# A change to a kernel

A Trainium2 kernel in raw Bass for eight cores. Each change is traced through the code before it is run; then its result is given, and at the end why.

## The inputs

From the reference program:

~~~python
D_MODEL = 1024
BATCH = 16
SEQ = 2048
DEPTH = 2
CHUNK = 64
N_MIXERS = 2
N_A = (DEPTH + 1) // 2
N_B = DEPTH // 2
CONV_W = 3
CONV_GROUPS = 16
HG_EXPAND = 128
HG_HEADS = D_MODEL // HG_EXPAND
HG_DV = D_MODEL // HG_HEADS
MEM_LEN = 256
X_HEADS = 4
X_HEAD_DIM = D_MODEL // X_HEADS
D_FF = ((8 * D_MODEL // 3 + 255) // 256) * 256
EPS = 1e-6
kernel_name = "hybrid_shortconv_hgrn2_memxattn"
def setup_inputs(seed: int = 0) -> dict:
    key = jax.random.key(seed)
    ks = jax.random.split(key, 24)
    d = D_MODEL
    def w(k, shape, fan_in):
        return jax.random.normal(k, shape, jnp.float32) * fan_in ** -0.5
    def gain(k, shape):
        return 1.0 + 0.02 * jax.random.normal(k, shape, jnp.float32)
    return {
        "x": jax.random.normal(ks[0], (BATCH, SEQ, d), jnp.float32),
        "mem": jax.random.normal(ks[1], (BATCH, MEM_LEN, d), jnp.float32),
        "norm_mix": gain(ks[2], (DEPTH, d)),
        "conv_w_in": w(ks[3], (N_A, d, 3 * d), d),
        "conv_w": w(ks[4], (N_A, CONV_W, d), CONV_W),
        "conv_w_out": w(ks[5], (N_A, d, d), d),
        "hgrn_w_in": w(ks[6], (N_B, d, 4 * d), d),
        "hgrn_w_out": w(ks[7], (N_B, d, d), d),
        "hgrn_norm": gain(ks[8], (N_B, d)),
        "hgrn_lb": 0.5 * jax.random.normal(ks[9], (DEPTH, d), jnp.float32),
        "norm_xattn": gain(ks[10], (DEPTH, d)),
        "norm_mem": gain(ks[11], (DEPTH, d)),
        "xattn_w_q": w(ks[12], (DEPTH, d, d), d),
        "xattn_w_kv": w(ks[13], (DEPTH, d, 2 * d), d),
        "xattn_w_o": w(ks[14], (DEPTH, d, d), d),
        "norm_ffn": gain(ks[15], (DEPTH, d)),
        "ffn_w_in": w(ks[16], (DEPTH, d, 2 * D_FF), d),
        "ffn_w_out": w(ks[17], (DEPTH, D_FF, d), D_FF),
        "final_norm": gain(ks[18], (d,)),
    }
~~~

## The kernel

This version passes the check below. Parts that the changes do not touch are left out, as marked.

~~~python
import numpy as np
from contextlib import ExitStack
import concourse.bass as bass
import concourse.mybir as mybir
from concourse.bass_utils import run_bass_kernel_spmd
F32 = mybir.dt.float32
BF16 = mybir.dt.bfloat16
U16 = mybir.dt.uint16
ALU = mybir.AluOpType
AF = mybir.ActivationFunctionType
AX = mybir.AxisListType
D = 1024
# ... lines 13 to 15 left out
NSLOT = 4
FFN_GROUPS = ((0, 8), (8, 8), (16, 6))
# ... lines 18 to 24 left out
        self.at = {}
# ... lines 26 to 32 left out
    def inc(self, name, key, by=1):
        self.count[name] = self.count.get(name, 0) + by
        self.at[(name, key)] = self.count[name]
        return self.sem(name), by
# ... lines 37 to 47 left out
    def wait_ge(self, name, key):
        v = self.led.value(name, key)
        if v > self.seen.get(name, 0):
            self.seen[name] = v
            self.e.wait_ge(self.led.sem(name), v)
def ffn_pairs(gi):
    f0, nf = FFN_GROUPS[gi]
# ... lines 55 to 74 left out
        for gi, (f0, nf) in enumerate(FFN_GROUPS):
# ... lines 76 to 83 left out
        for (wn, li, turned, r0, nkc, c0, ncol, dc) in blocks:
# ... lines 85 to 87 left out
CST_NAMES = ["g_mix0", "g_xa0", "g_mem0", "g_ffn0", "g_mix1", "g_xa1", "g_mem1", "g_ffn1",
             "g_fin", "gn", "cw0", "cw1", "cw2", "lb0", "lb1"]
CST_OFF = {n: 8 * i for i, n in enumerate(CST_NAMES)}
# ... lines 91 to 108 left out
def make_steps(NSEQ, NT):
    steps = []
    def add(kind, s, l, info, *uses):
# ... lines 112 to 119 stand in the diff
    def hat(l, k, cb):
        add("hat", 0, l, (k, cb), ("wqT" if k == "k" else "wo", l, cb // 4))
# ... lines 122 to 151 stand in the diff
            for i, (m, f) in enumerate(((4, kv), (5, kv), (6, hat), (7, hat))):
# ... lines 153 to 213 stand in the diff
    steps = make_steps(NSEQ, NT)
    stream = []
    place = {}
# ... lines 217 to 229 left out
    xd = nc.dram_tensor("xT", [NSEQ, D, S], F32, kind="ExternalInput").ap()
    md = nc.dram_tensor("memT", [NSEQ, D, MEM], F32, kind="ExternalInput").ap()
    wpd = nc.dram_tensor("wp", [len(WEIGHTS), 128, 8 * 512], F32, kind="ExternalInput").ap()
    cstd = nc.dram_tensor("cst", [128, NCST], F32, kind="ExternalInput").ap()
    ctabd = nc.dram_tensor("ctab", [128, 256], F32, kind="ExternalInput").ap()
    od = nc.dram_tensor("outT", [NSEQ, D, S], F32, kind="ExternalOutput").ap()
    memd = nc.dram_tensor("memn1", [128, 8 * 512], BF16, kind="Internal").ap()
    hatd = nc.dram_tensor("hat", [2, 2, NSEQ, 2, 128, 8, 512], BF16, kind="Internal").ap()
    es = ExitStack()
    sb = lambda name, shape, dt: es.enter_context(nc.sbuf_tensor(name, shape, dt))
    xT = sb("xT_sb", [128, 8, S], F32)
# ... lines 241 to 247 stand in the diff
    maskb = sb("maskb", [128, 128], BF16)
    lbt = sb("lbt", [128, 32], F32)
    sml = sb("sml", [128, 48], F32)
    car = sb("car", [128, 16], F32)
    mid = sb("mid", [128, 8], F32)
    carry = sb("carry", [128, 4], F32)
    dl = sb("dl", [128, 8], F32)
    dco = sb("dco", [128, 16], F32)
    PS = es.enter_context(nc.psum_tensor("ps", [128, 8 * 512], F32))
    led = Ledger(nc, es, table)
    inc = led.inc
# ... lines 259 to 261 left out
    def wf(k0, n):
        return W[:, int(k0 * 256):int(k0 * 256) + n]
    def wb(k0, n):
        return W[:, int(k0 * 256):int(k0 * 256) + n // 2].bitcast(BF16)
    def cc(name, c):
        o = CST_OFF[name] + c
# ... lines 268 to 280 stand in the diff
        if l == 1 and c >= 8:
            return aT[:, 6 + (c - 8) // 4, ((c - 8) % 4) * 512:((c - 8) % 4) * 512 + 512]
        return wb(MEMN_AT[l], 4096)[:, c * 512 + m0:c * 512 + m0 + n]
    def memraw(c):
        return wf(8, 4096)[:, c * 512:(c + 1) * 512]
    def kvT(d, m0, n):
        return wb(8, 4096)[:, d * 512 + m0:d * 512 + m0 + n]
    def stage(l, n):
        return wb(16 + 4 * (n % STAGES[l]), 2048)
# ... lines 290 to 322 left out
        s, name, tt = key
# ... lines 324 to 330 left out
    def tensor_program(e):
        pe = Engine(e, led)
        ring = {"banks": list(range(8)), "n": 0, "freed": {}}
        def take(key, freed, b=None):
# ... lines 335 to 342 left out
        def piece(k):
            pe.wait_ge("slot%d" % (k % NSLOT), k)
            return slots[k % NSLOT]
        def norm_sums(key, b=None):
            ps = take(("nrm", key), ("nrm_ln", key), b)
            for c in range(8):
# ... lines 349 to 367 stand in the diff
            if l == 0:
                pe.wait_ge("nrm_h", ((0, "mem", 0, 0), 7))
            else:
                pe.wait_ge("mld", 0)
            ps = take(("pkv", l, kv, d), ("pkv%d" % (d % 2), (l, kv, d)))
            for kc in range(8):
                mm = e.matmul(ps, lhsT=slot[:, kc, j * 128:(j + 1) * 128], rhs=memn(l, kc), start=(kc == 0), stop=(kc == 7))
            mm.then_inc(*inc("pe_pkv", (l, kv, d)))
            return "pe_pkv", (l, kv, d)
        def fold(i, l, kv, cb):
            slot = piece(piece_no(i))
            c = cb % 4
            for h in range(4):
# ... lines 381 to 389 left out
                mm.then_inc(*inc("pe_hat", (l, kv, cb, h)))
            return "pe_hat", (l, kv, cb, 3)
        def out_tile(slot, s, l, name, p, nkc, tt):
            for mo in range(4):
                key = (s, l, name, p, tt, mo)
                ps = take(("out",) + key, ("o_x", key))
                for kc in range(nkc):
                    mm = e.matmul(ps, lhsT=slot[:, kc, mo * 128:(mo + 1) * 128], rhs=aT[:, kc, tsl(tt)],
                                  start=(kc == 0), stop=(kc == nkc - 1))
                mm.then_inc(*inc("pe_out", key))
        def out(i, s, l, info):
            name, p, nkc, tt = info
            slot = piece(piece_no(i))
            if name == "conv":
                pe.wait_ge("cv_a", (s, 7, tt))
            elif name == "xa":
                pe.wait_ge("sx_t", (s, l, 16 + 4 * tt + 3))
            else:
                pe.wait_ge("ff_a", (s, l, int(name[3:]), nkc - 1, tt))
            out_tile(slot, s, l, name, p, nkc, tt)
            return "pe_out", (s, l, name, p, tt, 3)
# ... lines 411 to 423 stand in the diff
            return "pe_ffn", (key, 1)
        def turn(s, l, i):
            key = (s, l, i)
            ps = take(("tp", key), ("sx_t", key)).bitcast(BF16)
            pe.wait_ge("sx_n", key)
            for q in range(4):
                mm = e.transpose(blk(ps, q), blk(expP[i % 8], q), identb[:])
            mm.then_inc(*inc("pe_tp", key))
        def scores(st, s, l):
# ... lines 433 to 445 stand in the diff
            led.ends[piece_no(st)] = ("pe_sc", (s, l, 15))
            led.ends[piece_no(st, 1)] = ("pe_sc", (s, l, 31))
        def turns(s, l):
            for i in range(27, 32):
                turn(s, l, i)
        def hgrn(k0, s):
            def project(j, sec, h):
                g, tt = j // 4, j % 4
                slot = piece(k0 + 2 * g + (0 if sec < 2 else 1))
# ... lines 455 to 465 stand in the diff
                        t0 = tt * 512 + (2 * h + x) * 128
                        for kc in range(8):
                            mm = e.matmul(ps[:, x * 256:(x + 1) * 256], lhsT=hT[:, kc, t0:t0 + 128], rhs=slot[:, kc, 256:512],
                                          start=(x == 0 and kc == 0), stop=(x == 1 and kc == 7))
                if h == 1:
                    mm.then_inc(*inc(name, (s, j)))
                    if tt == 3 and sec in (1, 3):
                        led.ends[k0 + 2 * g + sec // 2] = (name, (s, j))
# ... lines 474 to 480 left out
            def attend(n, h):
                ps = take(("A", s, n, h), ("d_m", (s, n, h)), 5 + h)
                pe.wait_ge("d_q", (s, n))
                for b in range(4):
                    c0 = (4 * h + b) * 128
                    mm = e.matmul(ps[:, b * 128 + 64:b * 128 + 128], lhsT=h_k2[:, c0:c0 + 128],
                                  rhs=h_q2[n % 2][:, c0 + 64:c0 + 128], start=(b == 0), stop=(b == 3))
                    if b == 0:
                        for x in range(4):
                            c1 = (4 * h + x) * 128
                            e.matmul(ps[0:64, x * 128:x * 128 + 64], lhsT=h_k2[:, c1:c1 + 64],
                                     rhs=h_q2[n % 2][:, c1:c1 + 64], start=False, stop=False)
                mm.then_inc(*inc("h_A", (s, n, h)))
# ... lines 494 to 507 left out
            def close(n):
# ... lines 509 to 518 left out
                        pe.wait_ge("p_Sd", (s, n, h, b))
                        mm = e.matmul(blk(ps, b), lhsT=blk(h_Sd, 4 * h + b), rhs=blk(h_q2[n % 2], 4 * h + b),
                                      start=False, stop=(b == 3))
# ... lines 522 to 540 stand in the diff
                    square_sums(j - 2)
                project(j, 3, 0)
                project(j, 3, 1)
# ... lines 544 to 551 left out
            attend(n, 0)
            attend(n, 1)
# ... lines 554 to 574 left out
        pe.wait_ge("setup", 0)
        for i, (kind, s, l, info, _) in enumerate(steps):
# ... lines 577 to 598 left out
    def scalar_program(e):
        act = Engine(e, led)
        chain = {}
        def norm_ready(key, c):
            s, name, tt = key
            if name == "mix0":
# ... lines 605 to 608 left out
            elif name == "mem":
                act.wait_ge("mem", 0)
            else:
                stage_of = {"xa0": (0, "conv"), "xa1": (1, "hgrn"), "ffn0": (0, "xa"), "ffn1": (1, "xa"),
# ... lines 613 to 636 stand in the diff
            e.activation(out=r, in_=r, func=AF.Exp, scale=-0.5).then_inc(*inc("nrm_r", key))
        state = {"conv": [], "ffn": []}
        def conv(s, m, tt):
            k = (s, m, tt)
            done = state["conv"]
            two = done[-2] if len(done) > 1 else None
            i = len(done) % 2
            done.append(k)
            vb, uz = vcar[i], wf(2 * i, 512)
            act.wait_ge("pe_conv", k + (2,))
            if two is not None:
                act.wait_ge("cv_a", two)
            e.activation(out=uz, in_=bank(bank_of(("conv",) + k + (2,))), func=AF.Copy).then_inc(*inc("cv_u", k))
            if tt > 0:
                act.wait_ge("cv_c", (s, m, tt - 1))
                e.activation(out=vb[:, 0:2], in_=car[:, 2 * m:2 * m + 2], func=AF.Copy).then_inc(*inc("cv_h", k))
            act.wait_ge("cv_v", k)
            e.activation(out=uz, in_=vb[:, 2:514], func=AF.Copy, scale=cc("cw2", m)).then_inc(*inc("cv_z2", k))
            if tt + 1 < NT:
                if tt > 0:
                    act.wait_ge("cv_h", k)
                e.activation(out=car[:, 2 * m:2 * m + 2], in_=vb[:, 512:514], func=AF.Copy).then_inc(*inc("cv_c", k))
# ... lines 659 to 662 left out
        def fold(l, kv, cb):
# ... lines 664 to 666 left out
            for h in (0, 2):
                act.wait_ge("pe_hat", (l, kv, cb, h))
                e.activation(out=hat_to(l, kv, n, h), in_=hat_from(l, kv, cb, h), func=AF.Copy,
                             scale=1.0 / 16.0 if kv == "k" else 1.0).then_inc(*inc("hat0", (l, kv, cb, h)))
        def ffn_in(s, l, info):
            gi, lc0, tt = info
            for l2 in range(2):
                key = (s, l, gi, lc0 + l2, tt)
                done = state["ffn"]
                act.wait_ge("pe_ffn", (key, 0))
                if len(done) >= 2:
                    act.wait_ge("ff_a", done[-2])
# ... lines 679 to 684 stand in the diff
                if i >= 8:
                    act.wait_ge("pe_tp", (s, l, i - 8))
                ps = bank(bank_of(("sc", key)))
                c0 = 6 * (i % 8)
                for hh in range(2):
# ... lines 690 to 697 stand in the diff
                if n >= 1:
                    act.wait_ge("d_k", (s, n - 1))
# ... lines 700 to 716 left out
            def logs(j):
                g = j // 4
                act.wait_ge("a_T", (s, j))
                for h in range(2):
                    c = 2 * g + h
                    last = e.activation(out=half(h_L, h), in_=half(hT_T, h), func=AF.Ln, scale=lbt[:, c:c + 1], bias=lbt[:, 8 + c:9 + c])
                last.then_inc(*inc("a_ln", (s, j)))
# ... lines 724 to 726 left out
            def roots(n):
# ... lines 728 to 730 left out
                e.activation(out=h_ri, in_=bank(4, 2), func=AF.Ln, bias=EPS, scale=1.0 / 128.0).then_inc(*inc("a_rl", (s, n)))
                act.wait_ge("a_rl", (s, n))
                e.activation(out=h_ri, in_=h_ri, func=AF.Exp, scale=-0.5).then_inc(*inc("a_r", (s, n)))
            def squares(n):
                act.wait_ge("h_O", (s, n))
                e.activation(out=h_o2, in_=bank(6, 2), func=AF.Square).then_inc(*inc("a_sq", (s, n)))
# ... lines 737 to 748 stand in the diff
                values(j)
                if j >= 1:
                    squares(j - 1)
            n = NU - 1
            exps(n)
# ... lines 754 to 768 stand in the diff
            elif kind == "kv":
                keys_values(l, *info)
# ... lines 771 to 779 stand in the diff
                scores(s, l)
            elif kind == "hgrn":
                hgrn(s)
    def vector_program(e):
        dve = Engine(e, led)
        def norm_apply(key, cs=range(8)):
            s, name, tt = key
            dst = xT if name == "fin" else hT
            dve.wait_ge("nrm_r", key)
            for c in cs:
                e.scalar_tensor_tensor(out=dst[:, c, tsl(tt)], in0=norm_src(key, c), scalar=cc(gname[name], c), in1=nrm_f(key),
                                       op0=ALU.mult, op1=ALU.mult).then_inc(*inc("nrm_h", (key, c)))
        def memory_apply(l, c0):
            key = (0, "mem", 0)
            dve.wait_ge("nrm_r", key)
            for c in range(c0, c0 + 4):
                e.scalar_tensor_tensor(out=memn(l, c + 8 * l), in0=memraw(c), scalar=cc("g_mem%d" % l, c), in1=nrm_f(key),
                                       op0=ALU.mult, op1=ALU.mult).then_inc(*inc("nrm_h", (key + (l,), c)))
        state = {"conv": []}
        def conv(s, m, tt):
            k = (s, m, tt)
            done = state["conv"]
            two = done[-2] if len(done) > 1 else None
            i = len(done) % 2
            done.append(k)
            vb, uz = vcar[i], wf(2 * i, 512)
            if two is not None:
                dve.wait_ge("cv_z2", two)
                if two[2] + 1 < NT:
                    dve.wait_ge("cv_c", two)
            if tt == 0:
                e.memset(vb[:, 0:2], 0.0).then_inc(*inc("cv_m", k))
            dve.wait_ge("pe_conv", k + (1,))
            dve.wait_ge("cv_u", k)
            e.tensor_tensor(out=vb[:, 2:514], in0=bank(bank_of(("conv",) + k + (1,))), in1=uz,
                            op=ALU.mult).then_inc(*inc("cv_v", k))
            dve.wait_ge("cv_z2", k)
            if tt == 0:
                dve.wait_ge("cv_m", k)
            else:
                dve.wait_ge("cv_h", k)
            e.scalar_tensor_tensor(out=uz, in0=vb[:, 1:513], scalar=cc("cw1", m), in1=uz, op0=ALU.mult,
                                   op1=ALU.add).then_inc(*inc("cv_z1", k))
            dve.wait_ge("cv_z1", k)
            e.scalar_tensor_tensor(out=uz, in0=vb[:, 0:512], scalar=cc("cw0", m), in1=uz, op0=ALU.mult,
                                   op1=ALU.add).then_inc(*inc("cv_z0", k))
            dve.wait_ge("cv_z0", k)
            dve.wait_ge("pe_conv", k + (0,))
            if s == 0 and m == 6:
                dve.wait_ge("mst", 0)
            e.tensor_tensor(out=aT[:, m, tsl(tt)], in0=bank(bank_of(("conv",) + k + (0,))), in1=uz,
                            op=ALU.mult).then_inc(*inc("cv_a", k))
# ... lines 832 to 835 left out
        def fold(l, kv, cb):
# ... lines 837 to 839 left out
            for h in (1, 3):
                dve.wait_ge("pe_hat", (l, kv, cb, h))
                e.tensor_scalar(out=hat_to(l, kv, n, h), in0=hat_from(l, kv, cb, h), scalar1=1.0 / 16.0 if kv == "k" else 1.0,
                                scalar2=None, op0=ALU.mult).then_inc(*inc("hat1", (l, kv, cb, h)))
        def add_tile(s, l, name, p, tt):
            for mo in range(4):
# ... lines 846 to 850 left out
                e.tensor_tensor(out=xT[:, ca, tsl(tt)], in0=bank(bank_of(("out",) + key)), in1=xT[:, ca, tsl(tt)],
                                op=ALU.add).then_inc(*inc("o_x", key))
        def ffn_in(s, l, info):
            gi, lc0, tt = info
            for l2 in range(2):
# ... lines 856 to 858 left out
                e.tensor_tensor(out=aT[:, lc0 + l2, tsl(tt)], in0=bank(bank_of(("ffn", key, 1))), in1=silu_buf[l2],
                                op=ALU.mult).then_inc(*inc("ff_a", key))
# ... lines 861 to 866 left out
        def scores(s, l):
# ... lines 868 to 874 left out
            def weigh(i):
                key = (s, l, i)
                c0 = 6 * (i % 8)
                dve.wait_ge("sx_e", key)
                e.reciprocal(out=sml[:, c0 + 4:c0 + 6], in_=sml[:, c0 + 2:c0 + 4]).then_inc(*inc("sx_r", key))
                dve.wait_ge("sx_r", key)
                for hh in range(2):
                    pr = expP[i % 8][:, hh * 256:(hh + 1) * 256]
                    last = e.tensor_scalar(out=pr, in0=pr, scalar1=sml[:, c0 + 4 + hh:c0 + 5 + hh], scalar2=None, op0=ALU.mult)
                last.then_inc(*inc("sx_n", key))
# ... lines 885 to 896 stand in the diff
        def hgrn(s):
            if s == 0:
                for n in range(12, 16):
                    dve.wait_ge("st%d" % (n % 4), (1, n))
            e.memset(wf(28, 512), 0.0).then_inc(*inc("d_z", s))
            mid4 = mid[:].rearrange("p (h b) -> p h b", h=2)
            dl4 = dl[:].rearrange("p (h b) -> p h b", h=2)
            def scan(j):
                tt = j % 4
                dve.wait_ge("a_ln", (s, j))
                for h in range(2):
                    last = e.tensor_tensor_scan(out=half(h_L, h), data0=onesw, data1=half(h_L, h), initial=0.0,
                                                op0=ALU.mult, op1=ALU.add)
                last.then_inc(*inc("d_sc", (s, j)))
# ... lines 911 to 919 left out
                e.tensor_tensor(out=carry[:, 2 * (j % 2):2 * (j % 2) + 2], in0=h_L[:, 511:1024:512], in1=mid4[:, :, 3], op=ALU.subtract).then_inc(*inc("d_car", (s, j)))
                dve.wait_ge("d_car", (s, j))
                L8 = h_L.rearrange("p (c t) -> p c t", c=8)
                e.tensor_tensor(out=L8, in0=L8, in1=mid[:].unsqueeze(2).to_broadcast([128, 8, 128]),
                                op=ALU.subtract).then_inc(*inc("d_an", (s, j)))
            def finish(n):
# ... lines 926 to 931 left out
                for h in range(2):
                    last = e.scalar_tensor_tensor(out=half(h_y, h), in0=bank(6 + h), scalar=cc("gn", 2 * g + h),
                                                  in1=aT[:, 2 * g + h, tsl(tt)], op0=ALU.mult, op1=ALU.mult)
                last.then_inc(*inc("d_y", (s, n)))
            def closing(n):
# ... lines 937 to 939 left out
                e.tensor_tensor(out=aT[:, 2 * g:2 * g + 2, tsl(tt)], in0=h_y.rearrange("p (h t) -> p h t", h=2),
                                in1=h_ri.rearrange("p (h t) -> p h t", h=2), op=ALU.mult).then_inc(*inc("d_f", (s, n)))
            def decay(n):
# ... lines 943 to 945 left out
                e.scalar_tensor_tensor(out=h_k2, in0=hT_T, scalar=1.0, in1=h_E, op0=ALU.subtract, op1=ALU.mult).then_inc(*inc("d_k", (s, n)))
                dve.wait_ge("a_eb", (s, n))
                dve.wait_ge("a_qs", (s, n))
                for h in range(2):
                    c = 2 * g + h
                    last = e.scalar_tensor_tensor(out=half(h_q2[n % 2], h), in0=half(h_qs, h), scalar=lbt[:, 16 + c:17 + c],
                                                  in1=half(h_L, h), op0=ALU.mult, op1=ALU.mult)
                last.then_inc(*inc("d_q", (s, n)))
# ... lines 954 to 965 left out
            def states(n):
# ... lines 967 to 969 left out
                for h in range(2):
                    dve.wait_ge("h_P", (s, n, h))
                    ps = bank(7 - h)
                    for b in range(4):
# ... lines 974 to 985 left out
                        e.scalar_tensor_tensor(out=u, in0=before, scalar=dco[:, dc:dc + 1], in1=blk(ps, b), op0=ALU.mult,
                                               op1=ALU.add).then_inc(*inc("d_U", (s, n, h, b)))
# ... lines 988 to 1014 left out
            norm_apply((s, "xa1", 0))
            closing(n)
            for tt in (2, 3):
                add_tile(s, 1, "hgrn", 0, tt)
# ... lines 1019 to 1037 stand in the diff
            elif kind == "kv":
                keys_values(l, *info)
            elif kind == "hat":
                fold(l, *info)
            elif kind == "memap":
# ... lines 1043 to 1048 stand in the diff
            elif kind == "ffn_in":
                ffn_in(s, l, info)
            elif kind == "scores":
                scores(s, l)
            elif kind == "turns":
                turns(s, l)
            elif kind == "hgrn":
                hgrn(s)
    def gpsimd_program(e):
        pool = Engine(e, led)
        state = {"issued": 0}
        def fetch(upto):
            while state["issued"] < min(upto, len(stream)):
                k = state["issued"]
                name = stream[k]
                slot = slots[k % NSLOT]
                if k >= NSLOT:
                    pool.wait_ge(*led.end_of(k - NSLOT))
                if name[0] in ("khat", "vhat"):
                    kv, l = name[0][0], name[2]
                    for x in range(STAGES[l]):
                        n = hat_no(kv, 8 - STAGES[l] + x)
                        pool.wait_ge("st%d" % (n % STAGES[l]), (l, n))
                    src = hatd[0 if kv == "k" else 1, name[2], name[1], name[3]]
                    dma = e.dma_start(out=slot[:], in_=src)
                elif name[0] == "cin":
                    src = wpd[WEIGHTS[name]].rearrange("p (a b) -> p a b", b=512)
                    dma = e.dma_start(out=slot[:, :, 0:384], in_=src[:, :, 0:384])
                else:
                    dma = e.dma_start(out=slot[:].rearrange("p a b -> p (a b)"), in_=wpd[WEIGHTS[name]])
                dma.then_inc(*inc("slot%d" % (k % NSLOT), k, 16))
                state["issued"] += 1
        def hgrn(k0, s):
            def decayed(n):
                tt = n % 4
                for b in range(4):
                    for h in range(2):
# ... lines 1086 to 1092 left out
                        e.tensor_scalar(out=blk(h_Sd, 4 * h + b), in0=blk(h_U, 4 * h + (b + 3) % 4), scalar1=dco[:, dc:dc + 1],
                                        scalar2=None, op0=ALU.mult).then_inc(*inc("p_Sd", (s, n, h, b)))
            for j in range(NU + 1):
                if j % 4 == 0:
# ... lines 1097 to 1104 stand in the diff
            for k in sorted(ends_at.get(i, [])):
                fetch(k + 1 + NSLOT)
    def sync_program(e):
        sp = Engine(e, led)
        def load_x(s, tt):
            for cp in range(4):
                e.dma_start(out=xT[:, 2 * cp:2 * cp + 2, tsl(tt)],
                            in_=xd[s, cp * 256:(cp + 1) * 256, tsl(tt)].rearrange("(c p) t -> p c t", p=128)).then_inc(*inc("xi%d_%d" % (tt, cp), s, 16))
        def store_hat(l, kv, cb):
            n = hat_no(kv, cb)
            sp.wait_ge("hat0", (l, kv, cb, 2))
            sp.wait_ge("hat1", (l, kv, cb, 3))
            st = "st%d" % (n % STAGES[l])
            if kv == "k":
                for s in range(NSEQ):
                    e.dma_start(out=hatd[0, l, s, :, :, cb, :].rearrange("g p m -> p g m"),
                                in_=stage(l, n)[:, s * 1024:(s + 1) * 1024].rearrange("p (g m) -> p g m", g=2)).then_inc(*inc(st, (l, n), 16))
            else:
                p, c = cb // 4, cb % 4
# ... lines 1124 to 1132 stand in the diff
        for kind, s, l, info, _ in steps:
            if kind == "memap" and (l, info) == (1, (4,)):
                sp.wait_ge("nrm_h", ((0, "mem", 0, 1), 7))
                e.dma_start(out=memd, in_=aT[:, 6:8, :].rearrange("p a t -> p (a t)")).then_inc(*inc("mst", 0, 16))
            elif kind == "hat":
                store_hat(l, *info)
            elif kind == "nsum" and s == 0 and info == ("ffn0", NT - 1):
                sp.wait_ge("mst", 0)
                sp.wait_ge("cv_a", (0, 7, NT - 1))
                e.dma_start(out=wb(MEMN_AT[1], 4096), in_=memd).then_inc(*inc("mld", 0, 16))
            elif kind == "nsum" and info == ("ffn1", NT - 1) and s + 1 < NSEQ:
                sp.wait_ge("nrm_h", ((s, "ffn1", NT - 1), 7))
                for tt in range(2):
                    e.dma_start(out=wf(16 * tt, 4096).rearrange("p (c t) -> p c t", c=8),
# ... lines 1147 to 1158 stand in the diff
            sp.wait_ge("out%d" % tt, (NSEQ - 1, 3))
    with nc.Block() as block:
# ... lines 1161 to 1167 left out
def build_program(S, NSEQ):
    _, counted = emit(None, S, NSEQ)
    return emit(counted, S, NSEQ)[0]
_CACHE = {}
def kernel(**inputs):
# ... lines 1173 to 1181 left out
    cst = pack_consts(inputs)
# ... lines 1183 to 1192 left out
~~~

## The check

Each version is built for the chip and then run in the instruction-level simulator with its race detector on. The run must end, and the outputs must be finite and agree with the reference within bounds. A version can fail by a data race, a semaphore race, a deadlock, NaN or inf, wrong values, a read of memory that it has not written, or a refusal by the build. The simulator fills memory that was never written with NaN and refuses most reads of bytes that still belong to an earlier tile.

## Change 1, to the kernel above

~~~diff
--- before.py
+++ after.py
@@ -112,8 +112,9 @@
         steps.append((kind, s, l, info, [(s, u) for u in uses]))
     def conv(s, m, tt):
         add("conv", s, 0, (m, tt), ("cin", m))
-    def norm(s, name, tt, l=0):
-        add("nsq", s, l, (name, tt))
+    def squares(s, l, name, tt, c0=0, c1=8):
+        add("nsq", s, l, (name, tt, c0, c1))
+    def sums(s, l, name, tt):
         add("nsum", s, l, (name, tt))
     def kv(l, k, d):
         add("kv", 0, l, (k, d), ("w" + k, l, d // 4))
@@ -122,30 +123,50 @@
     def out(s, l, name, p, nkc, tt):
         w = {"conv": ("cout", p), "xa": ("vhat", s, l, p)}.get(name) or ("fo", l, int(name[3:]), p)
         add("out", s, l, (name, p, nkc, tt), w)
-    def closing_out(s, l, name, nkc, hook, filler, last):
+    def closing_out(s, l, name, nkc, hook, filler=(), first=None, ahead=False):
         for tt in range(NT):
-            out(s, l, name, 1, nkc, tt)
-            for f in filler[2 * tt:2 * tt + 2]:
+            out(s, l, name, 0, nkc, tt)
+            if tt == 0 and first is not None:
+                add(first, s, l, None)
+            for f in filler[4 * tt:4 * tt + 2]:
                 f()
             if tt:
-                add("nsum", s, l, (hook, tt - 1))
-            add("nsq", s, l, (hook, tt))
-        if last:
-            add("nsum", s, l, (hook, NT - 1))
+                sums(s, l, hook, tt - 1)
+            early = ahead and tt in (1, 2)
+            if early:
+                squares(s + 1, 0, "mix0", tt - 1)
+            else:
+                squares(s, l, hook, tt, 0, 4)
+            out(s, l, name, 1, nkc, tt)
+            for f in filler[4 * tt + 2:4 * tt + 4]:
+                f()
+            if early:
+                sums(s + 1, 0, "mix0", tt - 1)
+            squares(s, l, hook, tt, 0 if early else 4, 8)
     for s in range(NSEQ):
         if s == 0:
-            norm(s, "mix0", 0)
+            squares(s, 0, "mix0", 0)
+            sums(s, 0, "mix0", 0)
             conv(s, 0, 0)
-            norm(s, "mix0", 1)
-            for m, tt in ((0, 1), (1, 0), (1, 1)):
-                conv(s, m, tt)
-            norm(s, "mix0", 2)
-            for m, tt in ((0, 2), (1, 2), (2, 0), (2, 1), (2, 2)):
-                conv(s, m, tt)
-            norm(s, "mix0", 3)
-            for m, tt in ((0, 3), (1, 3), (2, 3)):
-                conv(s, m, tt)
-            norm(s, "mem", 0)
+            conv(s, 1, 0)
+            squares(s, 0, "mix0", 1)
+            sums(s, 0, "mix0", 1)
+            conv(s, 0, 1)
+            squares(s, 0, "mix0", 2)
+            conv(s, 1, 1)
+            sums(s, 0, "mix0", 2)
+            conv(s, 2, 0)
+            conv(s, 0, 2)
+            conv(s, 1, 2)
+            squares(s, 0, "mix0", 3)
+            conv(s, 2, 1)
+            sums(s, 0, "mix0", 3)
+            conv(s, 2, 2)
+            conv(s, 0, 3)
+            conv(s, 1, 3)
+            squares(s, 0, "mem", 0)
+            conv(s, 2, 3)
+            sums(s, 0, "mem", 0)
             for tt in range(NT):
                 conv(s, 3, tt)
                 add("memap", s, tt // 2, (4 * (tt % 2),))
@@ -153,61 +174,56 @@
                 for tt in range(NT):
                     conv(s, m, tt)
                     f(0, "k", 4 * (i % 2) + tt)
-            for tt in range(NT):
-                out(s, 0, "conv", 0, 8, tt)
-                kv(0, "v", 2 * tt)
-                kv(0, "v", 2 * tt + 1)
-            closing_out(s, 0, "conv", 8, "xa0", [lambda cb=cb: hat(0, "v", cb) for cb in range(8)], False)
+            closing_out(s, 0, "conv", 8, "xa0", [lambda d=d: kv(0, "v", d) for d in range(8)]
+                        + [lambda cb=cb: hat(0, "v", cb) for cb in range(8)])
         else:
-            for m in range(4):
-                for tt in range(2):
-                    conv(s, m, tt)
-                    if m == 0 and tt == 0:
-                        add("nsum", s - 1, 1, ("fin", NT - 1))
-            norm(s, "mix0", 2)
+            conv(s, 0, 0)
+            sums(s - 1, 1, "fin", NT - 1)
+            for m, tt in ((0, 1), (1, 0), (1, 1)):
+                conv(s, m, tt)
+            squares(s, 0, "mix0", 2)
+            conv(s, 2, 0)
+            sums(s, 0, "mix0", 2)
+            conv(s, 2, 1)
+            conv(s, 3, 0)
+            squares(s, 0, "mix0", 3)
+            conv(s, 3, 1)
             conv(s, 0, 2)
-            conv(s, 1, 2)
-            add("nsq", s, 0, ("mix0", 3))
-            conv(s, 2, 2)
-            add("nsum", s, 0, ("mix0", 3))
-            conv(s, 3, 2)
+            sums(s, 0, "mix0", 3)
+            for m in range(1, 4):
+                conv(s, m, 2)
             for m in range(4):
                 conv(s, m, 3)
             for m in range(4, 8):
                 for tt in range(NT):
                     conv(s, m, tt)
-            for tt in range(NT):
-                out(s, 0, "conv", 0, 8, tt)
-            closing_out(s, 0, "conv", 8, "xa0", [], False)
+            closing_out(s, 0, "conv", 8, "xa0")
         for l in range(2):
             if l == 1:
                 add("hgrn", s, 1, None, *([(n, g) for g in range(4) for n in ("hA", "hB")] + [("hout", 0), ("hout", 1)]))
             add("scores", s, l, None, ("khat", s, l, 0), ("khat", s, l, 1))
-            for tt in range(NT):
-                out(s, l, "xa", 0, 8, tt)
-                if tt == 0:
-                    add("turns", s, l, None)
-            closing_out(s, l, "xa", 8, "ffn%d" % l, [], False)
+            closing_out(s, l, "xa", 8, "ffn%d" % l, first="turns")
             for gi, (f0, nf) in enumerate(FFN_GROUPS):
                 for lc, q in enumerate(ffn_pairs(gi)):
                     for tt in range(NT):
                         add("ffn_in", s, l, (gi, 2 * lc, tt), ("fi", l, q))
                         if q == 0 and tt == 0:
-                            add("nsum", s, l, ("ffn%d" % l, NT - 1))
+                            sums(s, l, "ffn%d" % l, NT - 1)
+                        if (s, l, q, tt) == (0, 0, 0, 1):
+                            add("lb", 0, 0, None)
                     if s == 0 and l == 0 and q < 8:
                         for x in range(4):
                             (kv if q % 4 < 2 else hat)(1, "kv"[q // 4], 4 * (q % 2) + x)
                 name = "ffn%d" % gi
-                ahead = gi == 2 and l == 1 and s + 1 < NSEQ
-                for tt in range(NT):
-                    out(s, l, name, 0, nf, tt)
-                    if ahead and tt % 2:
-                        norm(s + 1, "mix0", tt // 2)
                 if gi < 2:
-                    for tt in range(NT):
-                        out(s, l, name, 1, nf, tt)
+                    for p in range(2):
+                        for tt in range(NT):
+                            out(s, l, name, p, nf, tt)
+                elif l == 0:
+                    closing_out(s, l, name, nf, "mix1")
                 else:
-                    closing_out(s, l, name, nf, "mix1" if l == 0 else "fin", [], l == 1 and s + 1 == NSEQ)
+                    closing_out(s, l, name, nf, "fin", ahead=s + 1 < NSEQ)
+    sums(NSEQ - 1, 1, "fin", NT - 1)
     return steps
 def emit(table, S, NSEQ):
     NT = S // 512
@@ -241,7 +257,7 @@
     hT = sb("hT_sb", [128, 8, S], BF16)
     aT = sb("aT_sb", [128, 8, S], BF16)
     slots = [sb("slot%d" % i, [128, 8, 512], BF16) for i in range(NSLOT)]
-    W = sb("work", [128, 46 * 256], F32)
+    W = sb("work", [128, 46 * 256 + 16], F32)
     cst = sb("cst_sb", [128, NCST], F32)
     identb = sb("identb", [128, 128], BF16)
     onesb = sb("onesb", [128, 128], BF16)
@@ -268,13 +284,18 @@
         return cst[:, o:o + 1]
     def tsl(tt):
         return slice(tt * 512, (tt + 1) * 512)
-    def nrm_at(key):
-        return (8, 12, 4) if key[1] == "xa1" and key[2] < NT - 1 else (36, 40, 6)
+    def nrm_early(key):
+        return key[1] == "xa1" and key[2] < NT - 1
+    def nrm_f_at(key):
+        return (8 if nrm_early(key) else 36.0625) + 2 * (key[2] % 2)
+    def nrm_q_at(key, c):
+        if nrm_early(key):
+            return 12 + c % 4
+        return 40.0625 + c if c < 6 else (22 if key[1] in ("ffn0", "ffn1") else 34.0625) + c - 6
     def nrm_f(key):
-        return wf(nrm_at(key)[0] + 2 * (key[2] % 2), 512)
+        return wf(nrm_f_at(key), 512)
     def nrm_q(key, c):
-        a = nrm_at(key)
-        return wb(a[1] + c % a[2], 512)
+        return wb(nrm_q_at(key, c), 512)
     MEMN_AT = (24, 0)
     STAGES = (2, 4)
     def memn(l, c, m0=0, n=512):
@@ -349,19 +370,19 @@
                 pe.wait_ge("nrm_sq", (key, c))
                 e.matmul(ps, lhsT=onesb[:], rhs=nrm_q(key, c), start=(c == 0),
                          stop=(c == 7)).then_inc(*inc("nrm_mm", (key, c)))
-        def h_ready(s, ph, tt):
-            pe.wait_ge("nrm_h", ((s, ph, tt), 7))
+        def h_ready(s, ph, tt, kc):
+            pe.wait_ge("nrm_h", ((s, ph, tt), kc))
         def conv(i, s, m, tt):
             slot = piece(piece_no(i))
-            h_ready(s, "mix0", tt)
-            for sec in range(3):
+            for sec in (2, 1, 0):
                 freed = [("cv_a", (s, m, tt)), ("cv_v", (s, m, tt)), ("cv_u", (s, m, tt))][sec]
                 ps = take(("conv", s, m, tt, sec), freed)
                 for kc in range(8):
+                    h_ready(s, "mix0", tt, kc)
                     mm = e.matmul(ps, lhsT=slot[:, kc, sec * 128:(sec + 1) * 128], rhs=hT[:, kc, tsl(tt)],
                                   start=(kc == 0), stop=(kc == 7))
                 mm.then_inc(*inc("pe_conv", (s, m, tt, sec)))
-            return "pe_conv", (s, m, tt, 2)
+            return "pe_conv", (s, m, tt, 0)
         def keys_values(i, l, kv, d):
             slot = piece(piece_no(i))
             j = d % 4
@@ -411,13 +432,13 @@
         def ffn_in(i, s, l, info):
             gi, lc0, tt = info
             slot = piece(piece_no(i))
-            h_ready(s, "ffn%d" % l, tt)
             for l2 in range(2):
                 key = (s, l, gi, lc0 + l2, tt)
                 for ab in range(2):
                     ps = take(("ffn", key, ab), ("ff_s" if ab == 0 else "ff_a", key))
                     co = ab * 256 + l2 * 128
                     for kc in range(8):
+                        h_ready(s, "ffn%d" % l, tt, kc)
                         mm = e.matmul(ps, lhsT=slot[:, kc, co:co + 128], rhs=hT[:, kc, tsl(tt)],
                                       start=(kc == 0), stop=(kc == 7))
                     mm.then_inc(*inc("pe_ffn", (key, ab)))
@@ -433,13 +454,13 @@
             for i in range(32):
                 key = (s, l, i)
                 slot = piece(piece_no(st, i // 16))
-                h_ready(s, "xa%d" % l, (i % 16) // 4)
                 ps = take(("sc", key), ("sx_e", key))
                 i0 = (i % 16) * 128
                 for kc in range(8):
+                    h_ready(s, "xa%d" % l, (i % 16) // 4, kc)
                     mm = e.matmul(ps, lhsT=hT[:, kc, i0:i0 + 128], rhs=slot[:, kc, :], start=(kc == 0), stop=(kc == 7))
                 mm.then_inc(*inc("pe_sc", key))
-                if i == 2:
+                if i == 1:
                     norm_sums((s, "xa%d" % l, NT - 1))
                 if i >= 5:
                     turn(s, l, i - 5)
@@ -455,11 +476,10 @@
                 b = (0, 2, 0, 2)[sec] + h
                 name = ("h_f", "h_q", "h_g", "h_v")[sec]
                 ps = take((name, s, j, h), (("a_T", "a_qs", "a_og", "a_v")[sec], (s, j)), b)
-                if sec == 0 and h == 0:
-                    h_ready(s, "mix1", tt)
                 if sec < 3:
                     co = (0, 256, 0)[sec] + h * 128
                     for kc in range(8):
+                        h_ready(s, "mix1", tt, kc)
                         mm = e.matmul(ps, lhsT=slot[:, kc, co:co + 128], rhs=hT[:, kc, tsl(tt)], start=(kc == 0), stop=(kc == 7))
                 else:
                     for x in range(2):
@@ -522,19 +542,19 @@
                 mm.then_inc(*inc("h_O", (s, n)))
             for j in range(NU):
                 project(j, 0, 0)
+                if j == 0:
+                    norm_sums((s, "mix1", NT - 1), 4)
                 project(j, 0, 1)
                 project(j, 1, 0)
                 project(j, 1, 1)
                 if j >= 1:
                     turn_k(j - 1)
                     attend(j - 1, 0)
-                    attend(j - 1, 1)
                 project(j, 2, 0)
                 if j >= 1:
+                    attend(j - 1, 1)
                     outer(j - 1, 0)
                 project(j, 2, 1)
-                if j == 0:
-                    norm_sums((s, "mix1", NT - 1), 4)
                 if j >= 1:
                     outer(j - 1, 1)
                 if j >= 2:
@@ -613,24 +633,21 @@
                             "mix1": (0, "ffn2"), "fin": (1, "ffn2")}[name]
                 act.wait_ge("o_x", (s,) + stage_of + (c // 4, tt, c % 4))
         def norm_squares(key, cs):
-            at = nrm_at(key)
             if key[1] == "xa1" and key[2] == NT - 1:
                 act.wait_ge("d_f", (key[0], NU - 1))
             for c in cs:
                 norm_ready(key, c)
-                if (at[1], c % at[2]) in chain:
-                    act.wait_ge(*chain[(at[1], c % at[2])])
-                chain[(at[1], c % at[2])] = ("nrm_mm", (key, c))
+                at = nrm_q_at(key, c)
+                if at in chain:
+                    act.wait_ge(*chain[at])
+                chain[at] = ("nrm_mm", (key, c))
                 e.activation(out=nrm_q(key, c), in_=norm_src(key, c), func=AF.Square).then_inc(*inc("nrm_sq", (key, c)))
-        def norm_begin(key):
-            norm_squares(key, range(nrm_at(key)[2]))
-        def norm_end(key):
-            at = nrm_at(key)
-            norm_squares(key, range(at[2], 8))
+        def norm_root(key):
             act.wait_ge("nrm_mm", (key, 7))
-            if (at[0], key[2] % 2) in chain:
-                act.wait_ge(*chain[(at[0], key[2] % 2)])
-            chain[(at[0], key[2] % 2)] = ("nrm_h", ((0, "mem", 0, 1) if key[1] == "mem" else key, 7))
+            at = nrm_f_at(key)
+            if at in chain:
+                act.wait_ge(*chain[at])
+            chain[at] = ("nrm_h", ((0, "mem", 0, 1) if key[1] == "mem" else key, 7))
             r = nrm_f(key)
             e.activation(out=r, in_=bank(bank_of(("nrm", key))), func=AF.Ln, bias=EPS, scale=1.0 / D).then_inc(*inc("nrm_ln", key))
             act.wait_ge("nrm_ln", key)
@@ -679,6 +696,7 @@
                 done.append(key)
                 e.activation(out=silu_buf[l2], in_=bank(bank_of(("ffn", key, 0))), func=AF.Silu).then_inc(*inc("ff_s", key))
         def scores(s, l):
+            norm_root((s, "xa%d" % l, NT - 1))
             for i in range(32):
                 key = (s, l, i)
                 act.wait_ge("sx_m", key)
@@ -690,8 +708,6 @@
                     last = e.activation(out=expP[i % 8][:, hh * 256:(hh + 1) * 256], in_=ps[:, hh * 256:(hh + 1) * 256], func=AF.Exp,
                                         bias=sml[:, c0 + hh:c0 + hh + 1], accum_out=sml[:, c0 + 2 + hh:c0 + 3 + hh])
                 last.then_inc(*inc("sx_e", key))
-                if i == 0:
-                    norm_end((s, "xa%d" % l, NT - 1))
         def hgrn(s):
             def exps(n):
                 act.wait_ge("d_an", (s, n))
@@ -737,12 +753,11 @@
             if s == 0:
                 for n in range(12, 16):
                     act.wait_ge("st%d" % (n % 4), (1, n))
+            norm_root((s, "mix1", NT - 1))
             for j in range(NU):
                 if j >= 1:
                     exps(j - 1)
                 gates(j)
-                if j == 0:
-                    norm_end((s, "mix1", NT - 1))
                 logs(j)
                 if j >= 2:
                     roots(j - 2)
@@ -754,15 +769,15 @@
             roots(n - 1)
             squares(n)
             act.wait_ge("d_q", (s, n))
-            norm_begin((s, "xa1", 0))
-            norm_end((s, "xa1", 0))
+            norm_squares((s, "xa1", 0), range(8))
+            norm_root((s, "xa1", 0))
             roots(n)
             for tt in range(1, NT - 1):
-                norm_begin((s, "xa1", tt))
-                norm_end((s, "xa1", tt))
-            norm_begin((s, "xa1", NT - 1))
-        act.wait_ge("lb_d", 0)
-        e.activation(out=lbt[:, 16:24], in_=lbt[:, 24:32], func=AF.Sigmoid).then_inc(*inc("lb_s", 0))
+                norm_squares((s, "xa1", tt), range(8))
+                norm_root((s, "xa1", tt))
+            norm_squares((s, "xa1", NT - 1), range(8))
+        act.wait_ge("setup", 0)
+        e.activation(out=lbt[:, 0:8], in_=onesb[:, 0:8], func=AF.Ln)
         for kind, s, l, info, _ in steps:
             if kind == "conv":
                 conv(s, *info)
@@ -771,9 +786,12 @@
             elif kind == "hat":
                 fold(l, *info)
             elif kind == "nsq":
-                norm_begin((s,) + info)
+                norm_squares((s,) + info[:2], range(info[2], info[3]))
             elif kind == "nsum":
-                norm_end((s,) + info)
+                norm_root((s,) + info)
+            elif kind == "lb":
+                act.wait_ge("lb_d", 0)
+                e.activation(out=lbt[:, 16:24], in_=lbt[:, 24:32], func=AF.Sigmoid).then_inc(*inc("lb_s", 0))
             elif kind == "ffn_in":
                 ffn_in(s, l, info)
             elif kind == "scores":
@@ -885,12 +903,12 @@
             for i in range(33):
                 if i < 32:
                     top(i)
+                if 1 <= i < 9:
+                    norm_apply((s, "xa%d" % l, NT - 1), (i - 1,))
                 if i >= 1:
                     weigh(i - 1)
                 if i >= 6:
                     place_turned(s, l, i - 6)
-                if 2 <= i < 10:
-                    norm_apply((s, "xa%d" % l, NT - 1), (i - 2,))
         def turns(s, l):
             for i in range(27, 32):
                 place_turned(s, l, i)
@@ -1019,19 +1037,21 @@
                 add_tile(s, 1, "hgrn", 1, tt)
                 norm_apply((s, "xa1", tt - 1))
         onesw = onesb[:, 0:1].to_broadcast([128, 512])
-        dve.wait_ge("cst1", 0)
-        e.tensor_copy(out=identb[:], in_=wf(0, 128))
-        e.tensor_copy(out=maskb[:], in_=wf(0.5, 128))
         e.memset(dl[:], 0.0)
         e.memset(onesb[:], 1.0).then_inc(*inc("setup", 0))
         dve.wait_ge("cst0", 0)
-        o0, o1 = CST_OFF["lb0"], CST_OFF["lb1"]
-        e.tensor_tensor(out=lbt[:, 24:32], in0=cst[:, o0:o0 + 8], in1=cst[:, o1:o1 + 8], op=ALU.subtract).then_inc(*inc("lb_d", 0))
-        dve.wait_ge("lb_s", 0)
-        e.tensor_scalar(out=lbt[:, 0:8], in0=lbt[:, 16:24], scalar1=0.5, scalar2=None, op0=ALU.mult)
-        e.tensor_scalar(out=lbt[:, 8:16], in0=lbt[:, 16:24], scalar1=-0.5, scalar2=1.0, op0=ALU.mult, op1=ALU.add).then_inc(*inc("lb_1", 0))
-        dve.wait_ge("lb_1", 0)
-        e.tensor_scalar(out=lbt[:, 16:24], in0=lbt[:, 16:24], scalar1=-0.5, scalar2=None, op0=ALU.mult).then_inc(*inc("lb_2", 0))
+        def tables():
+            dve.wait_ge("cst1", 0)
+            e.tensor_copy(out=identb[:], in_=wf(28, 128))
+            e.tensor_copy(out=maskb[:], in_=wf(28.5, 128))
+        def bounds():
+            o0, o1 = CST_OFF["lb0"], CST_OFF["lb1"]
+            e.tensor_tensor(out=lbt[:, 24:32], in0=cst[:, o0:o0 + 8], in1=cst[:, o1:o1 + 8], op=ALU.subtract).then_inc(*inc("lb_d", 0))
+            dve.wait_ge("lb_s", 0)
+            e.tensor_scalar(out=lbt[:, 0:8], in0=lbt[:, 16:24], scalar1=0.5, scalar2=None, op0=ALU.mult)
+            e.tensor_scalar(out=lbt[:, 8:16], in0=lbt[:, 16:24], scalar1=-0.5, scalar2=1.0, op0=ALU.mult, op1=ALU.add).then_inc(*inc("lb_1", 0))
+            dve.wait_ge("lb_1", 0)
+            e.tensor_scalar(out=lbt[:, 16:24], in0=lbt[:, 16:24], scalar1=-0.5, scalar2=None, op0=ALU.mult).then_inc(*inc("lb_2", 0))
         for kind, s, l, info, _ in steps:
             if kind == "conv":
                 conv(s, *info)
@@ -1043,6 +1063,10 @@
                 memory_apply(l, *info)
             elif kind == "nsum" and info[0] != "mem":
                 norm_apply((s,) + info)
+                if (s,) + info == (0, "mix0", 0):
+                    tables()
+            elif kind == "lb":
+                bounds()
             elif kind == "out":
                 name, p, _, tt = info
                 add_tile(s, l, name, p, tt)
@@ -1097,8 +1121,13 @@
                     fetch(k0 + j // 2 + NSLOT)
                 if j >= 1:
                     decayed(j - 1)
-        pool.wait_ge("setup", 0)
-        fetch(NSLOT)
+        fetch(1)
+        pool.wait_ge("xi0_3", 0)
+        fetch(2)
+        pool.wait_ge("xi2_3", 0)
+        fetch(3)
+        pool.wait_ge("xi3_3", 0)
+        fetch(4)
         for i, (kind, s, _, _, _) in enumerate(steps):
             if kind == "hgrn":
                 hgrn(piece_no(i), s)
@@ -1124,9 +1153,14 @@
                 dst = hatd[1, l, c // 2, p].rearrange("p (h x) m -> p h x m", x=2)[:, :, c % 2, :]
                 e.dma_start(out=dst, in_=stage(l, n).rearrange("p (h m) -> p h m", h=4)).then_inc(*inc(st, (l, n), 16))
         e.dma_start(out=cst[:], in_=cstd).then_inc(*inc("cst0", 0, 16))
-        e.dma_start(out=wf(0, 256), in_=ctabd).then_inc(*inc("cst1", 0, 16))
-        for tt in range(NT):
-            load_x(0, tt)
+        load_x(0, 0)
+        e.dma_start(out=wf(28, 256), in_=ctabd).then_inc(*inc("cst1", 0, 16))
+        sp.wait_ge("slot1", 1)
+        load_x(0, 1)
+        load_x(0, 2)
+        sp.wait_ge("slot2", 2)
+        load_x(0, 3)
+        sp.wait_ge("slot3", 3)
         for s in range(NSEQ):
             e.dma_start(out=wf(8, 4096).rearrange("p (c m) -> p c m", c=8)[:, :, s * MEM:(s + 1) * MEM],
                         in_=md[s].rearrange("(c p) m -> p c m", p=128)).then_inc(*inc("mem", 0, 16))
@@ -1147,12 +1181,15 @@
                                 in_=xd[s + 1, :, tsl(tt)].rearrange("(c p) t -> p c t", p=128)).then_inc(*inc("xs%d" % tt, s + 1, 16))
             elif kind == "nsum" and info[0] == "fin":
                 tt = info[1]
+                if tt == NT - 1 and s + 1 < NSEQ:
+                    sp.wait_ge("out%d" % (tt - 1), (s, 3))
+                    load_x(s + 1, tt - 1)
                 for cp in range(4):
                     sp.wait_ge("nrm_h", ((s, "fin", tt), 2 * cp + 1))
                     e.dma_start(out=od[s, cp * 256:(cp + 1) * 256, tsl(tt)].rearrange("(c p) t -> p c t", p=128),
                                 in_=xT[:, 2 * cp:2 * cp + 2, tsl(tt)]).then_inc(*inc("out%d" % tt, (s, cp), 16))
                 if tt == NT - 1 and s + 1 < NSEQ:
-                    for t2 in (2, 3, 0, 1):
+                    for t2 in (3, 0, 1):
                         sp.wait_ge("out%d" % t2, (s, 3))
                         load_x(s + 1, t2)
         for tt in range(NT):
~~~

### Trace

1. Hunks in order.
 - `make_steps`: `norm` is split into `squares` (kind "nsq", chunks c0:c1) and `sums` ("nsum"). `closing_out` now runs p=0 and p=1 alternately per tt, with fillers in both halves. The first-sequence and later conv orders change, and an "lb" step is added.
 - `W` grows by 16 fp32. Norm buffers move: `nrm_f` to 36.0625/38.0625, `nrm_q` to 40.0625+c, with c=6,7 at 34.0625/35.0625, or 22/23 for ffn norms.
 - Tensor: `h_ready` per kc, conv sections in order 2,1,0, `norm_sums` at i==1 in scores, `attend(j-1, 1)` later, mix1 sums earlier.
 - Scalar: `norm_root` replaces `norm_end`, an early Ln writes `lbt[:, 0:8]`, and Sigmoid moves into "lb".
 - Vector: `tables()` and `bounds()` are deferred, and `norm_apply` in scores shifts by one.
 - GpSimd and sync: the start is staggered on `xi*`/`slot*`; ctab goes to wf(28); `load_x(s+1, 2)` goes earlier.

2. Buffer bounds. `W` has 46*256+16 = 11792 columns. The last square starts at int(45.0625*256) = 11536 and takes 256 columns, ending at 11792. It fits exactly. `nrm_f` covers 36.0625..40.0625, and c=6,7 cover 34.0625..36.0625. The three ranges do not overlap. Where `vcar` and `silu_buf` lie is left out.

3. Do the ffn squares at 22..24 meet a live stage? `stage(0, 1)` is 20..24. Its stores are waited on by the fetch of "vhat" (`pool.wait_ge("st%d" ...)`), the tensor queue waits for that slot, and the square waits on `o_x` of the "xa" product. The chain is closed. Chunks 6,7 also wait on p=1 of tt=0, which the tensor queue issues after "turns". The hats of layer 1 reach 20..24 only after `pe_hat`, which follows the ffn0 sums on the tensor queue.

4. Squares reuse: `chain[at] = ("nrm_mm", (key, c))` with `at` the exact offset. With `ahead` and tt=1: root fin 0, squares mix0 0 (waits nrm_mm of fin 0), sums mix0 0, then squares fin 1 (waits nrm_mm of mix0 0). Each wait's producer stands earlier in the step order. `nrm_f` slot 0 goes fin 0, then mix0 0, on `nrm_h`. No cycle.

5. Conv order 2,1,0: ACT waits section 2, DVE waits 1 and then 0. The piece end is now `(s, m, tt, 0)`, which is the last one issued. Per m, the tt still ascend (m=0: 0,1,2,3), so `cv_c` of tt-1 exists. Sound.

6. Setup. Ln reads `onesb` after `setup`; DVE's later write to `lbt[:, 0:8]` waits for `lb_s`, which a later instruction of the FIFO ScalarE queue raises. "lb" stands in the ffn of layer 0, before hgrn. `tables()` waits `cst1`; memn(0) (24..32) covers wf(28), but DVE writes it only after its waits for `cv_z1` of earlier convs, which DVE raises on instructions behind its own copies. `identb` is first needed in turns, behind `sx_n`, which DVE raises later than the copies.

7. Start handshake: the pool fetches piece 0, waits `xi0_3` and fetches piece 1. Sync loads tt 0, waits slot1 and loads tt 1,2. The pool waits `xi2_3` and fetches piece 2; sync waits slot2 and loads tt 3; the pool waits `xi3_3` and fetches piece 3; sync waits slot3. It alternates without a cycle.

8. Scores: the tensor queue issues scores 0 and 1, then the norm sums. ACT roots first. DVE does top(0), top(1) and then chunk 0. Chunk 7 comes at i=8, and the tensor queue first needs tt=3 at i=12. Open-ended waits are absent. In hgrn, project(j,2,0) needs `a_T` of j, which gates(j) gives; the visible lines of exps(j-1) and gates do not need attend(j-1, 1).

9. Does the new `closing_out` keep weight pieces within four slots? Walk s=0, conv, with fillers kv v 0..7 and then hat v 0..7.
 - tt=0: out p0 uses cout0; kv 0,1 use wv0; out p1 uses cout1; kv 2,3 use wv0.
 - tt=1: cout0; kv 4,5 use wv1; cout1; kv 6,7 use wv1.
 - tt=2: cout0; `filler[8:10]` is hat 0,1, using ("wo", 0, 0); cout1; hat 2,3.
 - tt=3: cout0; hat 4,5, using ("wo", 0, 1); cout1; hat 6,7.

 By first use, the pieces are cout0=k, wv0=k+1, cout1=k+2, wv1=k+3, wo0=k+4, wo1=k+5.

10. The slot of k+4 is that of k: `slot = slots[k % NSLOT]`, NSLOT = 4. The fetch does `pool.wait_ge(*led.end_of(k - NSLOT))`, the end of cout0. cout0's last use is out p0 at tt=3. On the tensor queue that stands after hat 0..3, and the first of those runs `slot = piece(piece_no(i))`, which waits on `slot%d` for wo0. So the tensor queue waits for wo0, the pool waits for cout0's last product, and that product stands behind the waiting fold in the same queue. The cycle closes, and the pool's in-order stream stops too.

11. Was that present before? The old order ran all four p=0 products with wv0 and wv1, then cout1, wo0, wo1. cout0 ended before wo0 was needed, so wo0 took a free slot. The new alternation is what keeps cout0 alive.

12. Could a piece be fetched a second time instead? The lines that fill `stream` and `place` are left out. Uses are tagged `(s, u)` with the sequence, `place` is a dict, and `ends_at` gives a piece's end at a step. These fit one fetch per piece and sequence. Had the placement refetched cout0 and cout1 at tt=3, the cycle would vanish; no printed line shows it.

13. Other closings: xa uses vhat0 and vhat1 only, after khat0 and khat1, which fits four. ffn2 uses two pieces. Later conv sequences have no fillers. In s=1, cin0..cin3 alternate, exactly four, and cin4 comes after cin0 ends. Only the conv closing of s=0 needs five live pieces.

14. Weighing: norm buffers, setup and handshakes hold on the printed lines. The conv closing of the first sequence needs wo0 while cout0, cout1 and later pieces still hold the ring. With one fetch per piece this stops on every schedule, with no earlier fault seen. The forecast is a hang; the doubt is the unseen placement code.

Verdict before the run: it deadlocks (chance of passing: 24 in 100).

### Result

The version deadlocked.

~~~text
DeadlockException: Deadlock detected!
simulate(): machine quiescent with 5 timeline(s) still parked — deadlock:
  Core 0: PE waits for PL, PL waits for PE.
  Core 0: PE is stuck at I-1474 (EventSemaphore, just before kernel.py:409): s_slot0 (Sem103) is 64 and must be >= 80. PL I-33240 (DMACopy, kernel.py:1102) would add 16, but comes 1 instruction after I-33239, where PL is stuck; 30 more instructions would add to it.
  Core 0: PL is stuck at I-33239 (EventSemaphore, just before kernel.py:1102): s_pe_out (Sem119) is 20 and must be >= 28. PE I-1524 (Matmult, kernel.py:418) would add 1, but comes 50 instructions after I-1474, where PE is stuck; 619 more instructions would add to it.
  Core 0: ACT is stuck at I-22793 (EventSemaphore, just before kernel.py:686): s_pe_hat (Sem116) is 32 and must be >= 33. PE I-1477 (Matmult, kernel.py:409) would add 1, but comes 3 instructions after I-1474, where PE is stuck; 95 more instructions would add to it.
  Core 0: SP is stuck at I-34012 (EventSemaphore, just before kernel.py:1154): s_hat0 (Sem117) is 16 and must be >= 18. ACT I-22794 (Activation, kernel.py:686) would add 1, but comes 1 instruction after I-22793, where ACT is stuck; 47 more instructions would add to it.
  Core 0: DVE is stuck at I-27112 (EventSemaphore, just before kernel.py:860): s_pe_hat (Sem116) is 32 and must be >= 34. PE I-1477 (Matmult, kernel.py:409) would add 1, but comes 3 instructions after I-1474, where PE is stuck; 95 more instructions would add to it.
~~~

## Trying a fix

Steps 9 and 10 found it. `s_slot0` at 64 lacks wo0, the fifth piece of slot 0; `s_pe_out` at 20 is out p0 at tt=2, and 28 is cout0's last product, out p0 at tt=3. The repair must put the first "v" hat behind that product.

~~~diff
--- before.py
+++ after.py
@@ -175,6 +175,7 @@
                     conv(s, m, tt)
                     f(0, "k", 4 * (i % 2) + tt)
-            closing_out(s, 0, "conv", 8, "xa0", [lambda d=d: kv(0, "v", d) for d in range(8)]
-                        + [lambda cb=cb: hat(0, "v", cb) for cb in range(8)])
+            closing_out(s, 0, "conv", 8, "xa0", [lambda d=d: kv(0, "v", d) for d in range(8)])
+            for cb in range(8):
+                hat(0, "v", cb)
         else:
             conv(s, 0, 0)
~~~

During the alternating products only cout0, wv0, cout1 and wv1 are live, which fills exactly four slots. wo0 and wo1 are first needed when cout0 and wv0 have ended, and khat0 and khat1 then follow cout1 and wv1. The hats still precede the scores, as in the passing kernel. The remaining risk is a fault that the hang hid, most likely an overlap of the moved norm buffers with work buffers whose places are left out. Chance of passing: 77 in 100.

The patched version passed the check.

The run confirms that moving the eight "v" hats behind the closing products ends the hang and that no second fault follows; the patched version was not run on a chip. It cures the fault and keeps the alternation, but gives up the hats as fillers at tt=2 and tt=3. "The repair must put the first "v" hat behind that product" holds only with NSLOT at 4, cout0 fetched once and the pieces first used in this order. With kv 0 issued ahead of out p0 at tt=0, wo0 would take the slot of wv0, which ends with kv 3, and wo1 that of cout0, whose last product precedes hat 4; that order was not run.

## Why change 1 failed

The deciding rule is in the code: slots rotate by `k % NSLOT`, and the fetch of a piece waits with `pool.wait_ge(*led.end_of(k - NSLOT))`. A piece's last use must therefore stand on the tensor queue before that queue first waits for the piece NSLOT later. Before the change, all p=0 products preceded p=1 and the hats, which kept to this.

A chip would hang too: the Trainium skill's page on debugging hangs names unsatisfiable semaphore waits as a cause of hangs (not run).

The trace in hindsight. The forecast was right. Steps 9 and 10 decided it.

Step 13 is false: "needs five live pieces". Of the five pieces from cout0 to wo0, only cout0, cout1 and wo0 still have uses at the stop; wv0 ended with kv 3 at tt=0 and wv1 with kv 7 at tt=1. The fixed rotation gives the fifth piece cout0's slot, whatever has become free between them.

Step 14 repeats it in "cout0, cout1 and later pieces still hold the ring".

Step 12's doubt, whether cout0 could be fetched again, rested on left-out placement lines. The result settles it: the pool waits for the end of cout0 at tt=3. Step 8's bank release also rests partly on left-out lines; the patched version passed with those orders unchanged.

To carry over. When steps are reordered over a ring filled by fixed rotation, list pieces by first use and check that each piece's last use is issued before the consumer first waits for the piece NSLOT later, even when intermediate pieces have already ended.
